# Tidying the semaphore waits and stage counters around the gate/up groups, the HGRN stage entry and the cross-attention entry, with an added depth assertion

A Trainium2 kernel in raw Bass, reviewed for correctness before it was run.

## The reference

~~~python
import math
import jax, jax.numpy as jnp
from jax import lax
import numpy as np
D_MODEL = 1024
BATCH = 1
SEQ = 512
DEPTH = 2
MEM_LEN = 256
N_EVEN = (DEPTH + 1) // 2
N_ODD = DEPTH // 2
MIX_WIDTH = D_MODEL
EPS = 1e-6
Q_BLOCK = 128
HGRN_DIM = 128
HGRN_WIDTH = MIX_WIDTH // 2
HGRN_HEADS = HGRN_WIDTH // HGRN_DIM
HGRN_CHUNK = 64
DIFF_WIDTH = MIX_WIDTH - HGRN_WIDTH
DIFF_HEADS = 4
DIFF_V_DIM = DIFF_WIDTH // DIFF_HEADS
DIFF_QK_DIM = DIFF_V_DIM // 2
FOX_WIDTH = MIX_WIDTH // 2
FOX_HEADS = 8
FOX_DIM = FOX_WIDTH // FOX_HEADS
CONV_CH = MIX_WIDTH - FOX_WIDTH
CONV_WIDTH = 31
XATTN_HEADS = 4
XATTN_DIM = D_MODEL // XATTN_HEADS
D_FF = 2816
EVEN_IN = 4 * HGRN_WIDTH + 3 * DIFF_WIDTH
EVEN_SPLITS = [HGRN_WIDTH, 2 * HGRN_WIDTH, 3 * HGRN_WIDTH, 4 * HGRN_WIDTH,
               4 * HGRN_WIDTH + DIFF_WIDTH, 4 * HGRN_WIDTH + 2 * DIFF_WIDTH]
ODD_IN = 3 * FOX_WIDTH + FOX_HEADS + 2 * CONV_CH
ODD_SPLITS = [FOX_WIDTH, 2 * FOX_WIDTH, 3 * FOX_WIDTH, 3 * FOX_WIDTH + FOX_HEADS,
              3 * FOX_WIDTH + FOX_HEADS + CONV_CH]
kernel_name = "hybrid_hgrn2_diffattn_fox_conformer_trunk"
def rms_norm(x, g):
    xf = x.astype(jnp.float32)
    y = xf * lax.rsqrt(jnp.mean(xf * xf, axis=-1, keepdims=True) + EPS)
    return (y * g.astype(jnp.float32)).astype(x.dtype)
def layer_norm(x, g, b):
    xf = x.astype(jnp.float32)
    mu = jnp.mean(xf, axis=-1, keepdims=True)
    var = jnp.mean(jnp.square(xf - mu), axis=-1, keepdims=True)
    y = (xf - mu) * lax.rsqrt(var + EPS) * g.astype(jnp.float32) + b.astype(jnp.float32)
    return y.astype(x.dtype)
def swiglu(x, w_gate, w_up, w_down):
    return (jax.nn.silu(x @ w_gate) * (x @ w_up)) @ w_down
def to_heads(t, n_heads):
    b, s, _ = t.shape
    return t.reshape(b, s, n_heads, -1).transpose(0, 2, 1, 3)
def from_heads(t):
    b, n, s, d = t.shape
    return t.transpose(0, 2, 1, 3).reshape(b, s, n * d)
def alibi_slopes(n):
    return jnp.asarray(2.0 ** (-8.0 * np.arange(1, n + 1) / n), jnp.float32)
def causal_block_attention(q, k, v, bias_fn):
    seq = q.shape[2]
    scale = q.shape[-1] ** -0.5
    outs = []
    for blk in range(seq // Q_BLOCK):
        q0, q1 = blk * Q_BLOCK, (blk + 1) * Q_BLOCK
        logits = jnp.einsum('bgtd,bgsd->bgts', q[:, :, q0:q1], k[:, :, :q1]).astype(jnp.float32) * scale
        logits = logits + bias_fn(q0, q1)
        t_pos = jnp.arange(q0, q1)[:, None]
        s_pos = jnp.arange(q1)[None, :]
        logits = jnp.where(s_pos <= t_pos, logits, -jnp.inf)
        p = jax.nn.softmax(logits, axis=-1).astype(v.dtype)
        outs.append(jnp.einsum('bgts,bgsv->bgtv', p, v[:, :, :q1]))
    return jnp.concatenate(outs, axis=2)
def hgrn2_mixer(q, f_logit, inp, gate, lb, norm_g):
    f32 = jnp.float32
    bsz, seq, _ = q.shape
    lbh = jnp.maximum(lb.astype(f32), 0.0).reshape(HGRN_HEADS, 1, HGRN_DIM)
    z = to_heads(f_logit.astype(f32), HGRN_HEADS)
    logf = jnp.logaddexp(jnp.log(lbh), jnp.log1p(-lbh) + jax.nn.log_sigmoid(z))
    k = -jnp.expm1(logf)
    qh = to_heads(q.astype(f32), HGRN_HEADS)
    vh = to_heads(inp.astype(f32), HGRN_HEADS)
    nc = seq // HGRN_CHUNK
    def chunks(t):
        return t.reshape(bsz, HGRN_HEADS, nc, HGRN_CHUNK, -1).transpose(2, 0, 1, 3, 4)
    causal = jnp.tril(jnp.ones((HGRN_CHUNK, HGRN_CHUNK), bool))[:, :, None]
    def step(state, xs):
        qc, kc, vc, lfc = xs
        b = jnp.cumsum(lfc, axis=-2)
        decay = jnp.exp(jnp.where(causal, b[..., :, None, :] - b[..., None, :, :], -jnp.inf))
        scores = jnp.einsum('bhtd,bhsd,bhtsd->bhts', qc, kc, decay)
        o = (jnp.einsum('bhts,bhsv->bhtv', scores, vc)
             + jnp.einsum('bhtd,bhdv->bhtv', qc * jnp.exp(b), state))
        b_end = b[..., -1:, :]
        state = (jnp.exp(b_end)[..., 0, :, None] * state
                 + jnp.einsum('bhsd,bhsv->bhdv', kc * jnp.exp(b_end - b), vc))
        return state, o
    s0 = jnp.zeros((bsz, HGRN_HEADS, HGRN_DIM, HGRN_DIM), f32)
    _, o = lax.scan(step, s0, (chunks(qh), chunks(k), chunks(vh), chunks(logf)))
    o = o.transpose(1, 0, 3, 2, 4).reshape(bsz, seq, HGRN_HEADS, HGRN_DIM)
    o = rms_norm(o, norm_g.reshape(HGRN_HEADS, HGRN_DIM))
    o = o.reshape(bsz, seq, HGRN_WIDTH) * jax.nn.silu(gate.astype(f32))
    return o.astype(q.dtype)
def diff_attention(q, k, v, lam_p, norm_g, layer_idx):
    f32 = jnp.float32
    bsz, seq, _ = q.shape
    def split_maps(t):
        return t.reshape(bsz, seq, 2 * DIFF_HEADS, DIFF_QK_DIM).transpose(0, 2, 1, 3)
    vh = jnp.repeat(to_heads(v, DIFF_HEADS), 2, axis=1)
    slopes = jnp.repeat(alibi_slopes(DIFF_HEADS), 2)
    def alibi(q0, q1):
        t_pos = jnp.arange(q0, q1, dtype=f32)[:, None]
        s_pos = jnp.arange(q1, dtype=f32)[None, :]
        return -slopes[None, :, None, None] * (t_pos - s_pos)
    o = causal_block_attention(split_maps(q), split_maps(k), vh, alibi)
    o = o.reshape(bsz, DIFF_HEADS, 2, seq, DIFF_V_DIM).astype(f32)
    lam_init = 0.8 - 0.6 * math.exp(-0.3 * layer_idx)
    lp = lam_p.astype(f32)
    lam = jnp.exp(jnp.sum(lp[0] * lp[1])) - jnp.exp(jnp.sum(lp[2] * lp[3])) + lam_init
    o = o[:, :, 0] - lam * o[:, :, 1]
    o = rms_norm(o.transpose(0, 2, 1, 3), norm_g.reshape(DIFF_HEADS, DIFF_V_DIM)) * (1.0 - lam_init)
    return o.reshape(bsz, seq, DIFF_WIDTH).astype(q.dtype)
def even_mixer(hn, w_in, w_out, lb, hgrn_g, lam_p, diff_g, layer_idx):
    proj = hn @ w_in
    a_q, a_f, a_i, a_g, b_q, b_k, b_v = jnp.split(proj, EVEN_SPLITS, axis=-1)
    ya = hgrn2_mixer(a_q, a_f, a_i, a_g, lb, hgrn_g)
    yb = diff_attention(b_q, b_k, b_v, lam_p, diff_g, layer_idx)
    return jnp.concatenate([ya, yb], axis=-1) @ w_out
def odd_mixer(hn, w_in, w_out, f_bias, conv_w, conv_b, ln_g, ln_b):
    f32 = jnp.float32
    proj = hn @ w_in
    c_q, c_k, c_v, c_f, d_a, d_g = jnp.split(proj, ODD_SPLITS, axis=-1)
    logf = jax.nn.log_sigmoid(c_f.astype(f32) + f_bias.astype(f32))
    cum_f = jnp.cumsum(logf, axis=1).transpose(0, 2, 1)
    def forget_bias(q0, q1):
        return cum_f[:, :, q0:q1, None] - cum_f[:, :, None, :q1]
    yc = from_heads(causal_block_attention(to_heads(c_q, FOX_HEADS), to_heads(c_k, FOX_HEADS),
                                           to_heads(c_v, FOX_HEADS), forget_bias))
    u = d_a * jax.nn.sigmoid(d_g)
    conv = lax.conv_general_dilated(u, conv_w[:, None, :].astype(u.dtype), window_strides=(1,),
                                    padding=[(CONV_WIDTH - 1, 0)],
                                    dimension_numbers=('NWC', 'WIO', 'NWC'),
                                    feature_group_count=CONV_CH) + conv_b.astype(u.dtype)
    yd = jax.nn.silu(layer_norm(conv, ln_g, ln_b))
    return jnp.concatenate([yc.astype(hn.dtype), yd.astype(hn.dtype)], axis=-1) @ w_out
def cross_attention(hn, mem, mem_g, w_q, w_kv, w_o):
    q = to_heads(hn @ w_q, XATTN_HEADS)
    k, v = jnp.split(rms_norm(mem, mem_g) @ w_kv, 2, axis=-1)
    kh, vh = to_heads(k, XATTN_HEADS), to_heads(v, XATTN_HEADS)
    logits = jnp.einsum('bhtd,bhsd->bhts', q, kh).astype(jnp.float32) * (XATTN_DIM ** -0.5)
    p = jax.nn.softmax(logits, axis=-1).astype(vh.dtype)
    return from_heads(jnp.einsum('bhts,bhsv->bhtv', p, vh)) @ w_o
def setup_inputs(seed: int = 0) -> dict:
    key = jax.random.key(seed)
    ks = jax.random.split(key, 32)
    f32 = jnp.float32
    def nrm(k, shape, scale):
        return scale * jax.random.normal(k, shape, f32)
    def gain(k, shape):
        return 1.0 + 0.02 * jax.random.normal(k, shape, f32)
    return {
        "x": nrm(ks[0], (BATCH, SEQ, D_MODEL), 1.0),
        "mem": nrm(ks[1], (BATCH, MEM_LEN, D_MODEL), 1.0),
        "ffn_norm_pre": gain(ks[2], (DEPTH, 2, D_MODEL)),
        "ffn_norm_post": gain(ks[3], (DEPTH, 2, D_MODEL)),
        "ffn_w_gate": nrm(ks[4], (DEPTH, 2, D_MODEL, D_FF), D_MODEL ** -0.5),
        "ffn_w_up": nrm(ks[5], (DEPTH, 2, D_MODEL, D_FF), D_MODEL ** -0.5),
        "ffn_w_down": nrm(ks[6], (DEPTH, 2, D_FF, D_MODEL), D_FF ** -0.5),
        "mix_norm_pre": gain(ks[7], (DEPTH, D_MODEL)),
        "mix_norm_post": gain(ks[8], (DEPTH, D_MODEL)),
        "even_w_in": nrm(ks[9], (N_EVEN, D_MODEL, EVEN_IN), D_MODEL ** -0.5),
        "even_w_out": nrm(ks[10], (N_EVEN, MIX_WIDTH, D_MODEL), MIX_WIDTH ** -0.5),
        "hgrn_lb_logits": nrm(ks[11], (N_EVEN, HGRN_WIDTH), 0.5),
        "hgrn_norm_g": gain(ks[12], (N_EVEN, HGRN_WIDTH)),
        "diff_lambda": nrm(ks[13], (N_EVEN, 4, DIFF_QK_DIM), 0.1),
        "diff_norm_g": gain(ks[14], (N_EVEN, DIFF_WIDTH)),
        "odd_w_in": nrm(ks[15], (N_ODD, D_MODEL, ODD_IN), D_MODEL ** -0.5),
        "odd_w_out": nrm(ks[16], (N_ODD, MIX_WIDTH, D_MODEL), MIX_WIDTH ** -0.5),
        "fox_f_bias": 2.0 + nrm(ks[17], (N_ODD, FOX_HEADS), 0.1),
        "conv_w": nrm(ks[18], (N_ODD, CONV_WIDTH, CONV_CH), CONV_WIDTH ** -0.5),
        "conv_b": nrm(ks[19], (N_ODD, CONV_CH), 0.02),
        "conv_ln_g": gain(ks[20], (N_ODD, CONV_CH)),
        "conv_ln_b": nrm(ks[21], (N_ODD, CONV_CH), 0.02),
        "xattn_norm_pre": gain(ks[22], (DEPTH, D_MODEL)),
        "xattn_norm_post": gain(ks[23], (DEPTH, D_MODEL)),
        "mem_norm_g": gain(ks[24], (DEPTH, D_MODEL)),
        "xattn_w_q": nrm(ks[25], (DEPTH, D_MODEL, D_MODEL), D_MODEL ** -0.5),
        "xattn_w_kv": nrm(ks[26], (DEPTH, D_MODEL, 2 * D_MODEL), D_MODEL ** -0.5),
        "xattn_w_o": nrm(ks[27], (DEPTH, D_MODEL, D_MODEL), D_MODEL ** -0.5),
    }
def reference(x, mem, ffn_norm_pre, ffn_norm_post, ffn_w_gate, ffn_w_up, ffn_w_down,
              mix_norm_pre, mix_norm_post,
              even_w_in, even_w_out, hgrn_lb_logits, hgrn_norm_g, diff_lambda, diff_norm_g,
              odd_w_in, odd_w_out, fox_f_bias, conv_w, conv_b, conv_ln_g, conv_ln_b,
              xattn_norm_pre, xattn_norm_post, mem_norm_g, xattn_w_q, xattn_w_kv, xattn_w_o):
    lb_all = jnp.cumsum(jax.nn.softmax(hgrn_lb_logits.astype(jnp.float32), axis=0), axis=0)
    lb_all = lb_all - lb_all[0]
    def half_ffn(h, l, j):
        y = swiglu(rms_norm(h, ffn_norm_pre[l, j]), ffn_w_gate[l, j], ffn_w_up[l, j], ffn_w_down[l, j])
        return h + 0.5 * rms_norm(y, ffn_norm_post[l, j])
    h = x
    for l in range(DEPTH):
        h = half_ffn(h, l, 0)
        hn = rms_norm(h, mix_norm_pre[l])
        if l % 2 == 0:
            e = l // 2
            y = even_mixer(hn, even_w_in[e], even_w_out[e], lb_all[e], hgrn_norm_g[e],
                           diff_lambda[e], diff_norm_g[e], l)
        else:
            o = l // 2
            y = odd_mixer(hn, odd_w_in[o], odd_w_out[o], fox_f_bias[o], conv_w[o], conv_b[o],
                          conv_ln_g[o], conv_ln_b[o])
        h = h + rms_norm(y, mix_norm_post[l])
        y = cross_attention(rms_norm(h, xattn_norm_pre[l]), mem, mem_norm_g[l],
                            xattn_w_q[l], xattn_w_kv[l], xattn_w_o[l])
        h = h + rms_norm(y, xattn_norm_post[l])
        h = half_ffn(h, l, 1)
    return h
_drawn_inputs = setup_inputs
def setup_inputs(seed=0):
    import zlib
    import numpy as np
    out = dict(_drawn_inputs(seed))
    spreads = {}
    factors = {'ffn_norm_post': 3.301,
     'mix_norm_post': 3.229,
     'hgrn_norm_g': 6.443,
     'diff_lambda': 5.752,
     'diff_norm_g': 4.855,
     'fox_f_bias': 64.0,
     'conv_b': 4.166,
     'conv_ln_g': 32.907,
     'conv_ln_b': 32.947,
     'xattn_norm_pre': 3.721,
     'xattn_norm_post': 3.747}
    for name, (base, spread) in spreads.items():
        noise = np.random.default_rng([zlib.crc32(name.encode()), seed]).standard_normal(out[name].shape)
        drawn = base * np.exp(spread * noise) if base else spread * noise
        out[name] = __import__('jax').numpy.asarray(drawn.astype(out[name].dtype))
    for name, factor in factors.items():
        out[name] = (out[name] * factor).astype(out[name].dtype)
    return out
~~~

## The kernel before

This version passed the check below.

Parts that the change does not touch are left out, as marked.

~~~python
import math
from collections import Counter
import numpy as np
import concourse.bass as bass
from concourse import mybir
D = 1024
SEQ = 512
MEM = 256
FF = 2816
DEPTH = 2
P = 128
KT = D // P
TT = SEQ // P
MT = MEM // P
EPS = 1e-6
GC = 512
PK = 2
RAW_SLOTS = 4
SPLIT_SLOTS = 4
LOOKAHEAD = 3
HEAD = 128
FOX_HEADS = 8
CONV_W = 31
CONV_T = 4
FF_PASSES = ((0, 6), (6, 5))
NEG = -1e30
FFN_PRE, FFN_POST, MIX_PRE, MIX_POST, X_PRE, X_POST = 0, 32, 64, 80, 96, 112
MEM_G, HGRN_G, DIFF_G, CONV_B, LN_G, LN_B, CONV_TAPS = 128, 144, 148, 152, 156, 160, 164
N_VEC = CONV_TAPS + CONV_W * CONV_T
def stages():
    out = []
    def ffn(l, j):
        for n, (g0, ng) in enumerate(FF_PASSES):
            out.append(("gate_up", l, (j, n), ng, KT // PK))
            out.append(("down", l, (j, n), 2, ng))
    for l in range(DEPTH):
        ffn(l, 0)
        out.append(("even_in", l, None, 7, 4) if l % 2 == 0 else ("odd_in", l, None, 6, 4))
        out.append(("mix_out", l, None, 2, 4))
        out.append(("kv", l, None, 4, 4))
        out.append(("xq", l, None, 2, 4))
        out.append(("xo", l, None, 2, 4))
        ffn(l, 1)
    return out
EVEN_COLS = [("a_f", 512), ("a_q", 0), ("a_g", 1536), ("a_i", 1024), ("b_q", 2048), ("b_k", 2560), ("b_v", 3072)]
ODD_COLS = [("d_a", 1544), ("d_g", 2056), ("c_f", 1536), ("c_q", 0), ("c_k", 512), ("c_v", 1024)]
TOKEN_MAJOR = ("a_i", "b_v", "c_v")
DIFF_STEPS = [(h, b) for h in range(4) for b in range(TT)]
FOX_STEPS = [(h, b) for h in range(4) for b in range(TT)]
X_STEPS = [(h, b) for h in range(2) for b in range(TT)]
LEVELS = [64, 32, 16, 8, 4, 2, 1]
CROSS = [(1, 0), (2, 1), (3, 2), (2, 0), (3, 1), (3, 0)]
def build(nc, A, out):
    f32, f32r, bf16, i8 = mybir.dt.float32, mybir.dt.float32r, mybir.dt.bfloat16, mybir.dt.int8
    ALU, ACT, AX = mybir.AluOpType, mybir.ActivationFunctionType, mybir.AxisListType
    MUL, ADD, SUB = ALU.mult, ALU.add, ALU.subtract
    LAM_INIT = 0.8 - 0.6 * math.exp(-0.3 * 0)
    FLOAT = 4
    top = [(int(nc.sbuf_base) + 511) // 512 * 512]
    def place(name, shape, dt=f32, at=None, size=FLOAT):
        n = (int(np.prod(shape[1:])) * size + 31) // 32 * 32
        if at is None:
            at = top[0]
            top[0] += n
        assert at + n <= nc.sbuf_usable_end, (name, at + n - nc.sbuf_usable_end)
        return nc.alloc_sbuf_tensor_at(name, shape, dt, offset=at)
    NB = 4 * SEQ
# ... lines 68 to 131 left out
    UN = CONV_T * (U0 + SEQ)
# ... lines 133 to 146 left out
    PS = nc.alloc_psum_tensor("ps", [P, 8, 512], f32)
    flat = lambda t: t.rearrange("p a b -> p (a b)")
    blocks_of = lambda b0, b1: PS[:, b0:b1, :].rearrange("p a (b j) -> p (a b) j", j=P)
    def sem(name):
        return nc.alloc_semaphore(name)
# ... lines 152 to 164 left out
    var_ready, rstd_ready, diag_ready, spread_ready, spread_used = map(sem, (
        "var_ready", "rstd_ready", "diag_ready", "spread_ready", "spread_used"))
    gate_scaled, up_scaled, gate_silu, product_ready, mid_hi_ready, mid_lo_ready = map(sem, (
        "gate_scaled", "up_scaled", "gate_silu", "product_ready", "mid_hi_ready", "mid_lo_ready"))
    y_ready, proj_ready, v_ready, y_mixed = map(sem, ("y_ready", "proj_ready", "v_ready", "y_mixed"))
    scores_ready, negmax_ready, exp_done, probs_ready = map(sem, (
        "scores_ready", "negmax_ready", "exp_done", "probs_ready"))
# ... lines 172 to 180 left out
    STAGES = stages()
    total_pieces = sum(ng * n for _, _, _, ng, n in STAGES) - 3 * (DEPTH // 2)
    def group_pieces(kind, g, n):
        return 1 if kind == "odd_in" and ODD_COLS[g][0] == "c_f" else n
# ... lines 185 to 188 left out
    def from_h(kind, arg):
        return kind in ("even_in", "odd_in", "xq") or (kind == "gate_up" and arg[1] == 0)
    def gain_of(kind, l, arg):
        return {"even_in": MIX_PRE, "odd_in": MIX_PRE, "xq": X_PRE}[kind] + l * KT if kind != "gate_up" else \
            FFN_PRE + (2 * l + arg[0]) * KT
    def ends_sublayer(kind, arg):
        return kind in ("mix_out", "xo") or (kind == "down" and arg[1] == 1)
    def post_gain(kind, l, arg):
        return {"mix_out": MIX_POST, "xo": X_POST}[kind] + l * KT if kind != "down" else \
# ... lines 198 to 200 left out
    class Engine:
        def __init__(self, eng, chain):
            self.eng, self.chain = eng, chain
            self.made, self.seen, self.last = Counter(), Counter(), None
            self.piece = self.group = 0
        def run(self, ins, s=None, n=1):
# ... lines 207 to 212 left out
        def await_(self, s, n=1):
            self.seen[s.name] += n
            self.eng.wait_ge(s, self.seen[s.name])
        def release_banks(self):
            self.eng.wait_ge(*self.last).then_inc(bank_free[self.group % 2], 1)
# ... lines 218 to 222 left out
    def _(sp):
# ... lines 224 to 266 left out
        piece = 0
        for kind, l, arg, ng, np_ in STAGES:
            if kind == "gate_up":
                j, n = arg
# ... lines 271 to 282 left out
            for g in range(ng):
                for kp in range(group_pieces(kind, g, np_)):
                    if kind == "down":
                        j, n = arg
# ... lines 287 to 298 left out
                    piece += 1
        assert piece == total_pieces
        for t in range(TT):
            sp.wait_ge(y_mixed, KT + 2 * (t + 1))
# ... lines 303 to 305 left out
    def _(pool):
        E = Engine(pool, pool_step)
# ... lines 308 to 349 left out
        products = 0
        for kind, l, arg, ng, np_ in STAGES:
            if from_h(kind, arg):
                power(TT)
            if kind == "gate_up":
                def multiply(n):
                    pool.wait_ge(gate_silu, n)
                    pool.wait_ge(up_scaled, n)
                    g.tensor_tensor(up[:], gate[:], up[:], MUL).then_inc(product_ready, 1)
                first = straight_groups(ng)
                for q in range(first):
# ... lines 361 to 373 left out
    def _(act):
        E = Engine(act, scalar_step)
# ... lines 376 to 397 left out
        def input_from_y(ready=None):
            for k in range(KT):
                if ready is not None:
                    E.await_(ready)
                E.run(a(xhi[:, k, :], y[:, k, :], ACT.Copy), xhi_ready)
# ... lines 403 to 406 left out
        def attention(n_steps, nk_of, scale, n_blocks, o_copy):
            t0, o0 = E.seen[probsT_ready.name], E.seen[o_ready.name]
            for i in range(n_steps + 2):
                if i < n_steps:
# ... lines 411 to 436 left out
        for p in range(LOOKAHEAD):
            split(p)
        mids = 0
        for kind, l, arg, ng, np_ in STAGES:
            base_piece = E.piece
            early = from_h(kind, arg)
# ... lines 443 to 451 left out
            if kind == "gate_up":
                def body(base, g, n, tile, skip_split=False):
                    for kp in range(4):
                        if not (skip_split and kp == 0):
                            split(base + kp + LOOKAHEAD, g)
                    act.wait_ge(gate_scaled, n)
                    a(gate[:], gate[:], ACT.Silu).then_inc(gate_silu, 1)
                    act.wait_ge(product_ready, n)
                    a(mid_hi[:, tile, :], up[:], ACT.Copy).then_inc(mid_hi_ready, 1)
                first = straight_groups(ng)
                for q in range(first):
                    body(base_piece + 4 * q, 0, mids + q + 1, slice(2 * q, 2 * q + 2), early and q == 0)
                with act.Fori(0, (ng - first) // 2) as i:
                    for q in range(2):
                        body(base_piece + 4 * (first + q), 2 * i, mids + first + q + 1 + 2 * i,
                             bass.ds(2 * (first + q) + 4 * i, 2))
                mids += ng
                E.made[mid_hi_ready.name] = mids
                E.last = (mid_hi_ready, mids)
                E.piece += 4 * ng
                E.group += ng
                continue
            for g in range(ng):
                for kp in range(group_pieces(kind, g, np_)):
                    if early and g == 0 and kp == 0:
                        E.piece += 1
# ... lines 478 to 481 left out
                if kind in ("mix_out", "xo", "down"):
# ... lines 483 to 486 left out
                    else:
                        E.seen[y_ready.name] += 4
                elif name in TOKEN_MAJOR:
                    dst = {"a_i": a_v, "b_v": b_v, "c_v": c_v}[name]
                    E.group_done()
                    for t in range(TT):
                        E.run(a(dst[:, t, :], PS[:, bank + t, :], ACT.Copy, scale=rstd_in[:, t:t + 1]), v_ready)
                    E.release_banks()
                elif kind == "kv" and g >= 2:
                    E.group_done()
                    E.run(a(x_v[:, :, (g - 2) * GC:(g - 1) * GC], PS[:, bank:bank + MT, :], ACT.Copy), v_ready)
                    E.release_banks()
                else:
# ... lines 500 to 559 left out
    def _(dve):
        E = Engine(dve, vector_step)
        v = nc.vector
        def split(base, g=0):
            slot = base % RAW_SLOTS
            dve.wait_ge(hi_made, base + 1 + 4 * g)
            v.tensor_tensor(flat(wlo[:, slot]), flat(raw[:, slot]), flat(whi[:, slot]).bitcast(f32),
                            SUB).then_inc(lo_made, 1)
# ... lines 568 to 599 left out
        def close_sublayer(kind, l, arg, bank, next_gain):
# ... lines 601 to 606 left out
            for k in range(KT):
# ... lines 608 to 610 left out
                E.run(v.scalar_tensor_tensor(out=h[:, k, :], in0=y[:, k, :], scalar=vec[:, gain + k:gain + k + 1],
                                             in1=h[:, k, :], op0=MUL, op1=ADD), h_ready)
                if k >= 1 and next_gain is not None:
                    input_lo(k - 1, next_gain)
            if next_gain is not None:
                input_lo(KT - 1, next_gain)
        def attention(n_steps, nk_of, scale, differential, meanwhile=None):
            for i in range(n_steps + 1):
                if i < n_steps:
# ... lines 620 to 624 left out
                    E.run(v.tensor_scalar(negmax[:, i % 2, :], negmax[:, i % 2, :], scale, None, MUL), negmax_ready)
                if meanwhile is not None:
                    meanwhile(2)
                if i >= 1:
# ... lines 629 to 639 left out
                    else:
                        E.run(v.tensor_scalar(p0, p0, recip[:, j, 0:1], None, MUL), probs_ready)
                        E.run(v.tensor_scalar(p1, p1, recip[:, j, 1:2], None, MUL), probs_ready)
        dve.wait_ge(small_loaded, 32)
        E.run(v.tensor_tensor(lam_in[:, 0:4:2, :], lam_in[:, 0:4:2, :], lam_in[:, 1:4:2, :], MUL))
        E.own()
# ... lines 646 to 660 left out
        E.await_(rstd_ready)
        for t in range(MT):
            E.run(v.tensor_scalar(mem_in[:, t, :], mem_in[:, t, :], rstd[:, t:t + 1], None, MUL), mem_scaled)
        E.await_(transposed)
        E.run(v.tensor_copy(memT[:].rearrange("p a b -> p (a b)"), flat(PS[:, 4:8, :])), memT_ready)
        E.await_(tables_ready)
        E.run(v.tensor_copy(head_sel[:], head_sel_f[:]))
        E.run(v.tensor_scalar(alibi[:], position[:], slope[:, 0:1], None, MUL))
        E.own()
        dve.wait_ge(*E.last).then_inc(lo_made, RAW_SLOTS)
        def conv_steps():
            for c in range(CONV_T):
                for w in range(CONV_W):
                    tap = vec[:, CONV_TAPS + CONV_T * w + c:CONV_TAPS + CONV_T * w + c + 1]
                    if w == 0:
                        E.run(v.tensor_scalar(conv[:, c, :], u[:, c, 0:SEQ], tap,
                                              vec[:, CONV_B + c:CONV_B + c + 1], MUL, ADD))
                    else:
                        E.own()
                        E.run(v.scalar_tensor_tensor(out=conv[:, c, :], in0=u[:, c, w:w + SEQ], scalar=tap,
                                                     in1=conv[:, c, :], op0=MUL, op1=ADD),
                              conv_ready if w == CONV_W - 1 else None)
                    yield
        conv_left = conv_steps()
        def convolve(n):
            for _ in range(n):
                next(conv_left, None)
        for p in range(LOOKAHEAD):
            split(p)
        for k in range(KT):
            input_lo(k, FFN_PRE)
        mids = 0
        for n_stage, (kind, l, arg, ng, np_) in enumerate(STAGES):
            base_piece = E.piece
            stats = from_h(kind, arg)
            other = 4 * ((E.group + 1) % 2)
            if kind == "gate_up":
                def body(base, g, n, tile, with_stats=False, bank=0):
                    for kp in range(4):
                        split(base + kp + LOOKAHEAD, g)
                        if kp == 0 and with_stats:
                            input_stats(other)
                    if with_stats:
                        input_spread(other)
                    dve.wait_ge(pieces_used, base + 4 + SPLIT_SLOTS + 4 * g)
                    dve.wait_ge(product_ready, n - 1)
                    v.tensor_tensor(gate[:], PS[:, bank:bank + 2, :],
                                    rsb[:].unsqueeze(1).broadcast_to([P, 2, SEQ]), MUL).then_inc(gate_scaled, 1)
                    dve.wait_ge(mid_lo_ready, n - 1)
                    v.tensor_tensor(up[:], PS[:, bank + 2:bank + 4, :],
                                    rsb[:].unsqueeze(1).broadcast_to([P, 2, SEQ]), MUL).then_inc(up_scaled, 1)
                    dve.wait_ge(up_scaled, n).then_inc(bank_free[bank // 4], 1)
                    dve.wait_ge(mid_hi_ready, n)
                    v.tensor_tensor(mid_lo[:, tile, :], up[:], mid_hi[:, tile, :].bitcast(f32),
                                    SUB).then_inc(mid_lo_ready, 1)
                first = straight_groups(ng)
                for q in range(first):
                    body(base_piece + 4 * q, 0, mids + q + 1, slice(2 * q, 2 * q + 2), stats and q == 0,
                         4 * ((E.group + q) % 2))
                with dve.Fori(0, (ng - first) // 2) as i:
                    for q in range(2):
                        body(base_piece + 4 * (first + q), 2 * i, mids + first + q + 1 + 2 * i,
                             bass.ds(2 * (first + q) + 4 * i, 2), False, 4 * ((E.group + first + q) % 2))
                mids += ng
                E.last = (mid_lo_ready, mids)
                E.piece += 4 * ng
                E.group += ng
                continue
            if kind == "mix_out":
                memory_lo(l)
            first_bank = 4 * (E.group % 2)
            if kind == "odd_in":
                E.run(v.memset(u[:, :, 0:U0], 0.0))
            for g in range(ng):
                bank = 4 * (E.group % 2)
                name = column_name(kind, g)
                for kp in range(group_pieces(kind, g, np_)):
                    split_next()
                    if stats and g == 0 and kp == 0:
                        input_stats(other)
                    if kind == "odd_in" and g >= 3:
                        convolve(5)
                if stats and g == 0:
                    input_spread(other)
                if kind in ("down", "mix_out", "xo"):
                    E.group_done()
                    for c in range(4):
                        k = 4 * g + c
                        if kind == "down" and arg[1] == 1:
                            E.run(v.tensor_tensor(y[:, k, :], PS[:, bank + c, :], y[:, k, :], ADD), y_ready)
                        else:
                            E.run(v.tensor_copy(y[:, k, :], PS[:, bank + c, :]), y_ready)
                    E.release_banks()
                elif name in TOKEN_MAJOR or (kind == "kv" and g >= 2):
                    pass
                elif name == "c_f":
                    E.group_done()
                    E.run(v.tensor_tensor(c_z[:, 0, :], PS[0:FOX_HEADS, bank, :], rsb[0:FOX_HEADS, :], MUL))
                    E.release_banks()
                    E.run(v.tensor_scalar(c_z[:, 0, :], c_z[:, 0, :], fbias[:, 0:1], None, ADD), proj_ready)
                    E.await_(softplus_ready)
                    E.run(v.scalar_tensor_tensor(out=c_z[:, 0, :], in0=c_z[:, 0, :], scalar=0.0,
                                                 in1=c_z[:, 1, :], op0=ALU.min, op1=SUB))
                    E.own()
                    E.run(v.tensor_tensor_scan(c_z[:, 2, :], ones[0:FOX_HEADS, 0:1].broadcast_to([FOX_HEADS, SEQ]),
                                               c_z[:, 0, :], 0.0, MUL, ADD))
                    E.own()
                    E.run(v.tensor_scalar(c_z[:, 0, :], c_z[:, 2, :], -8.0, None, MUL), cum_ready)
                    E.await_(cum_hi_ready)
                    E.run(v.tensor_tensor(cum_lo[:], c_z[:, 0, :], cum_hi[:].bitcast(f32), SUB), cum_lo_ready)
                else:
                    E.group_done()
                    if kind == "kv":
                        E.run(v.tensor_copy(x_k[:, 4 * g:4 * g + 4, :], PS[:, bank:bank + 4, 0:MEM]), proj_ready)
                    else:
                        dst = {"a_f": a_b, "a_q": a_q, "a_g": a_g, "b_q": b_q, "b_k": b_k, "d_g": sg,
                               "c_q": c_q, "c_k": c_k}.get(name)
                        dst = dst[:] if dst is not None else u[:, :, U0:] if name == "d_a" else \
                            x_q[:, 4 * g:4 * g + 4, :]
                        E.run(v.tensor_tensor(dst, PS[:, bank:bank + 4, :],
                                              rsb[:].unsqueeze(1).broadcast_to([P, 4, SEQ]), MUL), proj_ready)
                    E.release_banks()
                    if name == "a_f":
                        E.await_(softplus_ready)
                        E.run(v.scalar_tensor_tensor(out=logf[:], in0=a_b[:], scalar=0.0, in1=soft[:],
                                                     op0=ALU.min, op1=SUB))
                        E.own()
                        for hd in range(4):
                            for t in range(TT):
                                tok = slice(t * P, (t + 1) * P)
                                E.run(v.tensor_tensor_scan(a_b[:, hd, tok], ones[:], logf[:, hd, tok], 0.0, MUL, ADD))
                    if name == "d_g":
                        E.await_(sigmoid_ready)
                        E.run(v.tensor_tensor(u[:, :, U0:], u[:, :, U0:], sg[:], MUL))
                        E.own()
                E.group += 1
            if kind == "even_in":
                E.group_done()
                E.await_(v_ready, 0)
                E.run(v.memset(scoresT[:], 0.0))
                bflat = flat(a_b[:])
                def halves(t, L):
                    t = t.rearrange("p (b r j) -> p b r j", r=2, j=L)
                    return t[:, :, 0, :], t[:, :, 1, :]
                def level_sub(n):
                    L = LEVELS[n]
                    nb = 4 * SEQ // (2 * L)
                    left, right = halves(bflat, L)
                    ref = left[:, :, L - 1:L].broadcast_to([P, nb, L])
                    if n >= 2:
                        dve.wait_ge(level_scores, n - 1)
                    dl, dr = halves(lv[:, n % 2, :], L)
                    E.run(v.tensor_tensor(dl, ref, left, SUB))
                    E.run(v.tensor_tensor(dr, right, ref, SUB), level_diff)
                def level_mul(n):
                    L = LEVELS[n]
                    E.await_(level_exp)
                    dl, dr = halves(lv[:, n % 2, :], L)
                    kl, _ = halves(flat(a_k[:]), L)
                    _, qr = halves(flat(a_q[:]), L)
                    E.run(v.tensor_tensor(dl, dl, kl, MUL))
                    E.run(v.tensor_tensor(dr, dr, qr, MUL), level_ready)
                def level_merge(n):
                    E.await_(level_scores)
                    if n:
                        dve.wait_ge(level_merged, n)
                    E.run(v.copy_predicated(scoresT[:], level_mask[:, n, :].unsqueeze(1).broadcast_to([P, 16, P]),
                                            blocks_of(4 * (n % 2), 4 * (n % 2) + 4)), level_merged)
                n_levels = len(LEVELS)
                level_sub(0)
                for n in range(n_levels):
                    if n + 1 < n_levels:
                        level_sub(n + 1)
                    level_mul(n)
                    if n >= 1:
                        level_merge(n - 1)
                level_merge(n_levels - 1)
                level_merge(n_levels)
                b4 = a_b[:].rearrange("p h (t j) -> p (h t) j", j=P)
                E.run(v.tensor_tensor(lv[:, 1, :].rearrange("p (t j) -> p t j", j=P),
                                      b4[:, :, P - 1:P].broadcast_to([P, 16, P]), b4, SUB), level_diff)
                E.await_(decay_ready, 3)
                E.run(v.tensor_tensor(lv[:, 0, :], lv[:, 0, :], flat(a_q[:]), MUL))
                E.run(v.tensor_tensor(lv[:, 1, :], lv[:, 1, :], flat(a_k[:]), MUL))
# ... lines 845 to 903 left out
    def _(pe):
        E = Engine(pe, None)
# ... lines 906 to 927 left out
        def attention(n_steps, qk, blocks, pv):
            e0, c0, o0 = E.seen[exp_done.name], E.seen[probsT_copied.name], E.seen[o_copied.name]
            def scores(i):
                if i >= 2:
# ... lines 932 to 934 left out
            for i in range(n_steps):
# ... lines 936 to 948 left out
                E.run(pv(i, PS[:, 6 + i % 2, :]), o_ready)
            E.seen[exp_done.name] = e0 + 2 * n_steps
            E.seen[probsT_copied.name] = c0 + n_steps
            E.seen[o_copied.name] = o0 + n_steps
            pe.wait_ge(exp_done, e0 + 2 * n_steps)
            pe.wait_ge(o_copied, o0 + n_steps)
# ... lines 955 to 979 left out
        T = nc.tensor.transpose
# ... lines 981 to 997 left out
            for t in range(MT):
                last = T(memo[:, k, t * P:(t + 1) * P], mem_in[:, t, k * P:(k + 1) * P], ident[:])
        E.run(last, transposed)
        pe.wait_ge(transposed, E.made[transposed.name]).then_inc(pieces_used, SPLIT_SLOTS)
        E.await_(memT_ready)
        mids = 0
        for kind, l, arg, ng, np_ in STAGES:
            stats = from_h(kind, arg)
            if kind != "kv" and (stats or kind in ("mix_out", "xo")):
                E.seen[xlo_ready.name] += KT
            x_ready = E.seen[xlo_ready.name] - KT
            if kind == "kv":
                E.seen[m_lo_ready.name] += KT
            if kind == "gate_up":
                def body(base, g, group, n, with_stats=False):
                    bank = 4 * (group % 2)
                    for kp in range(4):
                        weights(base + kp, g)
                        if kp == 0:
                            pe.wait_ge(bank_free[group % 2], group // 2 + n)
                        pe.wait_ge(xlo_ready, x_ready + 2 * kp + 2)
                        slot = (base + kp) % SPLIT_SLOTS
                        feature_major(slot, kp, 4, bank, xhi, xlo, lambda a_, b_: 2 * a_ + b_).then_inc(pieces_used, 1)
                        if with_stats and kp == 2:
                            input_sums(group)
                        if with_stats and kp == 3:
                            spread(4 * ((group + 1) % 2) + 1)
                            unread[(group + 1) % 2] = True
                def input_sums(group):
                    wait_banks(group + 1)
                    for k in range(KT):
                        E.await_(h_squared)
                        last = column_sums(4 * ((group + 1) % 2), 0, y[:, k, :], k == 0, k == KT - 1)
                    E.run(last, h_summed)
                first = straight_groups(ng)
                for q in range(first):
                    wait_banks(E.group + q)
                    body(E.piece + 4 * q, 0, E.group + q, 0, stats and q == 0)
                with pe.Fori(0, (ng - first) // 2) as i:
                    for q in range(2):
                        body(E.piece + 4 * (first + q), 2 * i, E.group + first + q, i)
                E.piece += 4 * ng
                E.group += ng
                continue
            if kind == "down":
                m0 = mids
                mids += ng * 0 + np_
            for g in range(ng):
                wait_banks(E.group)
                bank = 4 * (E.group % 2)
                other = 4 * ((E.group + 1) % 2)
                name = column_name(kind, g)
                n_kp = group_pieces(kind, g, np_)
                for kp in range(n_kp):
                    weights(E.piece)
                    slot = E.piece % SPLIT_SLOTS
                    if kind == "down":
                        pe.wait_ge(mid_lo_ready, m0 + kp + 1)
                        last = feature_major(slot, kp, n_kp, bank, mid_hi, mid_lo, lambda a_, b_: 2 * a_ + b_)
                    elif kind == "kv":
                        pe.wait_ge(m_lo_ready, E.seen[m_lo_ready.name])
                        last = feature_major(slot, kp, 4, bank, m_hi, m_lo, lambda a_, b_: 2 * a_ + b_, MEM) \
                            if g < 2 else token_major(slot, kp, 4, bank, m_hi, m_lo, MT)
                    else:
                        pe.wait_ge(xlo_ready, x_ready + (KT if name == "c_f" else 2 * kp + 2))
                        last = forget_gates(slot, bank) if name == "c_f" else \
                            token_major(slot, kp, 4, bank, xhi, xlo, TT) if name in TOKEN_MAJOR else \
                            feature_major(slot, kp, 4, bank, xhi, xlo, lambda a_, b_: 2 * a_ + b_)
                    last.then_inc(pieces_used, 1)
                    E.piece += 1
                    if stats and g == 0 and kp == 2:
                        wait_banks(E.group + 1)
                        for k in range(KT):
                            E.await_(h_squared)
                            last = column_sums(other, 0, y[:, k, :], k == 0, k == KT - 1)
                        E.run(last, h_summed)
                    if stats and g == 0 and kp == 3:
                        spread(other + 1)
                        unread[(E.group + 1) % 2] = True
                    if ends_sublayer(kind, arg) and g == 1 and kp == 2:
                        for c in range(4):
                            E.await_(ring_squared)
                            E.run(column_sums(other, 0, ring[:, E.made[ring_summed.name] % 4, :], c == 0, False),
                                  ring_summed)
                E.group += 1
            if ends_sublayer(kind, arg):
                for c in range(4):
                    E.await_(ring_squared)
                    E.run(column_sums(other, 0, ring[:, E.made[ring_summed.name] % 4, :], False, c == 3), ring_summed)
                spread(bank + 1)
                unread[bank // 4] = True
            if kind == "even_in":
# ... lines 1090 to 1138 left out
                for half in range(2):
                    for t in range(4):
                        E.await_(ring_squared)
                        E.run(column_sums(0, 16 * half + 4 * t, ring[:, E.made[ring_summed.name] % 4, :], True, True),
                              ring_summed)
                    for t in range(4):
                        spread(1 + t)
            if kind == "odd_in":
                for q in range(2):
                    wait_banks(E.group + q)
                E.await_(cum_lo_ready)
                def qk(i):
                    pair, qb = i // TT, i % TT
                    nk = (qb + 1) * P
                    for m in range(2):
                        o = PS[:, 2 * (i % 2) + m, :]
                        r = slice(64 * m, 64 * m + 64)
                        sel = head_sel[:, 2 * pair + m, :]
                        mm(o[:, 0:nk], c_q[r, pair, qb * P:nk], c_k[r, pair, 0:nk], start=True, stop=False)
                        mm(o[:, 0:nk], sel, cum_lo[:, 0:nk], start=False, stop=False)
                        mm(o[:, 0:nk], sel, cum_hi[:, 0:nk], start=False, stop=False)
                        last = mm(o[:, qb * P:nk], ident_bf[:], causal_neg[:], start=False, stop=True)
                    return last
                def pv(i, o):
                    pair, qb = i // TT, i % TT
                    for m in range(2):
                        c = (2 * pair + m) * 64
                        for kt in range(qb + 1):
                            last = mm(o[64 * m:64 * m + 64, 0:P], c_v[:, kt, c:c + 64],
                                      probsT[:, m * (qb + 1) + kt, :], start=kt == 0, stop=kt == qb)
                    return last
                attention(16, qk, lambda i: [(m, kt) for m in range(2) for kt in range(i % TT + 1)], pv)
                E.await_(conv_ready, CONV_T)
                for c in range(CONV_T):
                    last = column_sums(0, 0, conv[:, c, :], c == 0, c == CONV_T - 1)
                E.run(last, conv_summed)
                spread(1)
                for c in range(CONV_T):
                    E.await_(ring_squared)
                    E.run(column_sums(0, TT, ring[:, E.made[ring_summed.name] % 4, :], c == 0, c == CONV_T - 1),
                          ring_summed)
                spread(2)
            if kind == "xq":
                for q in range(2):
                    wait_banks(E.group + q)
                E.seen[v_ready.name] += 0
                def qk(i):
                    pair, qb = i // TT, i % TT
                    for m in range(2):
                        for kt in range(2):
                            ft = 2 * (2 * pair + m) + kt
                            last = mm(PS[:, 2 * (i % 2) + m, 0:MEM], x_q[:, ft, qb * P:(qb + 1) * P], x_k[:, ft, :],
                                      start=kt == 0, stop=kt == 1)
                    return last
                def pv(i, o):
                    pair = i // TT
                    for m in range(2):
                        for half in range(2):
                            n = 2 * m + half
                            c = (4 * pair + n) * P
                            for kt in range(MT):
                                last = mm(o[:, n * P:(n + 1) * P], x_v[:, kt, c:c + P], probsT[:, 2 * m + kt, :],
                                          start=kt == 0, stop=kt == MT - 1)
                    return last
                attention(8, qk, lambda i: [(m, kt) for m in range(2) for kt in range(MT)], pv)
        pe.wait_ge(h_ready, KT * (1 + 4 * DEPTH))
        for t in range(TT):
            for i in range(2):
                for k in range(4):
                    last = T(PS[:, 2 * t + i, k * P:(k + 1) * P], h[:, 4 * i + k, t * P:(t + 1) * P], ident[:])
                E.run(last, transposed)
    block_ctx.__exit__(None, None, None)
INPUTS = ["x", "mem", "ffn_norm_pre", "ffn_norm_post", "ffn_w_gate", "ffn_w_up", "ffn_w_down",
          "mix_norm_pre", "mix_norm_post", "even_w_in", "even_w_out", "hgrn_norm_g", "diff_lambda",
          "diff_norm_g", "odd_w_in", "odd_w_out", "fox_f_bias", "conv_w", "conv_b", "conv_ln_g", "conv_ln_b",
          "xattn_norm_pre", "xattn_norm_post", "mem_norm_g", "xattn_w_q", "xattn_w_kv", "xattn_w_o"]
def kernel(**inputs):
    import concourse.bacc as bacc
    from concourse.bass_utils import run_bass_kernel_spmd
    nc = bacc.Bacc("TRN2", target_bir_lowering=False, num_devices=1)
    arrays, tensors = {}, {}
    for name in INPUTS:
        a = np.ascontiguousarray(inputs[name])
        arrays[name + "_dram"] = a
        tensors[name] = nc.dram_tensor(name + "_dram", a.shape, mybir.dt.from_np(a.dtype), kind="ExternalInput").ap()
    out = nc.dram_tensor("out_dram", (1, SEQ, D), mybir.dt.float32, kind="ExternalOutput").ap()
    build(nc, tensors, out)
    r = run_bass_kernel_spmd(nc, [arrays], core_ids=[0])
    return r.results[0]["out_dram"]
~~~

## The change

The change removes synchronisation and bookkeeping that does nothing. The Vector engine no longer waits for a count of zero before the very first gate/up group or at the start of the HGRN work, and the Tensor engine drops an addition of zero to its record of `v_ready`. The counter update for the down stages is written plainly as one assignment. An assertion records that the kernel is built for exactly one even layer.

~~~diff
--- before.py
+++ after.py
@@ -7,8 +7,9 @@
 SEQ = 512
 MEM = 256
 FF = 2816
 DEPTH = 2
+assert (DEPTH + 1) // 2 == 1
 P = 128
 KT = D // P
 TT = SEQ // P
 MT = MEM // P
@@ -702,12 +703,15 @@
                             input_stats(other)
                     if with_stats:
                         input_spread(other)
                     dve.wait_ge(pieces_used, base + 4 + SPLIT_SLOTS + 4 * g)
-                    dve.wait_ge(product_ready, n - 1)
+                    started = not isinstance(n, int) or n > 1
+                    if started:
+                        dve.wait_ge(product_ready, n - 1)
                     v.tensor_tensor(gate[:], PS[:, bank:bank + 2, :],
                                     rsb[:].unsqueeze(1).broadcast_to([P, 2, SEQ]), MUL).then_inc(gate_scaled, 1)
-                    dve.wait_ge(mid_lo_ready, n - 1)
+                    if started:
+                        dve.wait_ge(mid_lo_ready, n - 1)
                     v.tensor_tensor(up[:], PS[:, bank + 2:bank + 4, :],
                                     rsb[:].unsqueeze(1).broadcast_to([P, 2, SEQ]), MUL).then_inc(up_scaled, 1)
                     dve.wait_ge(up_scaled, n).then_inc(bank_free[bank // 4], 1)
                     dve.wait_ge(mid_hi_ready, n)
@@ -795,9 +799,8 @@
                         E.own()
                 E.group += 1
             if kind == "even_in":
                 E.group_done()
-                E.await_(v_ready, 0)
                 E.run(v.memset(scoresT[:], 0.0))
                 bflat = flat(a_b[:])
                 def halves(t, L):
                     t = t.rearrange("p (b r j) -> p b r j", r=2, j=L)
@@ -1039,10 +1042,9 @@
                 E.piece += 4 * ng
                 E.group += ng
                 continue
             if kind == "down":
-                m0 = mids
-                mids += ng * 0 + np_
+                m0, mids = mids, mids + np_
             for g in range(ng):
                 wait_banks(E.group)
                 bank = 4 * (E.group % 2)
                 other = 4 * ((E.group + 1) % 2)
@@ -1180,9 +1182,8 @@
                 spread(2)
             if kind == "xq":
                 for q in range(2):
                     wait_banks(E.group + q)
-                E.seen[v_ready.name] += 0
                 def qk(i):
                     pair, qb = i // TT, i % TT
                     for m in range(2):
                         for kt in range(2):
~~~

## The check

The check is the build for the chip, then a run in the instruction-level simulator with its race detector on. The run must end, and the outputs must be finite and agree with the reference within bounds. The ways it can end:

A. it passes
B. a data race: two accesses to the same memory (SBUF, PSUM or DRAM) that nothing orders, a PSUM bank conflict among them
C. a semaphore race: a wait that different increments can meet, or an increment or clear that is not ordered with a wait and can change what the wait sees
D. deadlock or hang: instructions wait on each other for ever, whether the build finds the cycle, the simulator stops, or the run times out
E. NaN or inf turns up in an output or on the way
F. wrong values: finite, but they differ from the reference by more than the check allows
G. a read of memory that was never written or still holds another tile's data, or an access out of bounds
H. the build refuses the kernel: no space, an operand or instruction that the hardware rules do not allow, or a check of the builder such as low-precision accumulation
I. the chip stops the program with an error

## The review, before the run

**First gate/up group on the Vector engine.** This is the only edit that removes waits from a hot path, so it carries the most risk.
- `gate` and `up` are written by the Vector engine. `gate` is rewritten in place by the Scalar engine's Silu, and `up` is rewritten by the Pool multiply.
- The protection against reuse is `dve.wait_ge(product_ready, n - 1)` for `gate` and `dve.wait_ge(mid_lo_ready, n - 1)` for `up`.
- With `started = not isinstance(n, int) or n > 1`, both waits vanish only when `n` is the Python integer 1.
- In the straight part `n = mids + q + 1`, and `mids` starts at 0 and grows by `ng` per gate_up stage. So `n` is 1 only at the first group of the first pass. The dropped waits there were `>= 0`, which any semaphore value meets and which order nothing.
- At `q = 1` of that pass `n` is 2, and both waits stay at 1. The second pass starts at `n = 7`, and its waits stay at 6.

**Loop trips.** Inside `dve.Fori`, `n` is `mids + first + q + 1 + 2 * i`, built on the loop value. It is not an `int`, so the first operand is true and the comparison `n > 1` is never evaluated on a runtime value. Both waits are emitted in the loop body. If the loop value were an integer, `n` would still be above 1 whenever `first >= 1`. If `first` were 0, only `n = 1` would lose its waits, and they would be for zero.

**What still orders the first group.**
- The PSUM banks are read after `dve.wait_ge(pieces_used, base + 4 + SPLIT_SLOTS + 4 * g)`, which is kept.
- `rsb` comes from `input_spread(other)`, whose body is not shown. The removed waits were at count zero and could not have ordered that write. Later first groups use the same call with waits that are also unrelated to `rsb`.
- The two scaling instructions now sit back to back. They write `gate` and `up` and read different PSUM banks, and each has one SBUF tensor input. The two-input quadrant hang described on the Trainium skill's VectorE page therefore has no candidate here.
- The increments on `gate_scaled`, `up_scaled`, `bank_free` and `mid_lo_ready` are untouched, so every consumer's count still matches.

**HGRN entry.** `E.await_(v_ready, 0)` added 0 to this engine's record and waited for the recorded value.
- The only even_in stage at `DEPTH = 2` is at layer 0, after the ffn stages alone. The token-major branch on the Vector engine is `pass`, so its record of `v_ready` is 0 there and the wait was for `>= 0`.
- The following `v.memset(scoresT[:], 0.0)` still comes after `E.group_done()`.
- The value data `a_v` is not read by the visible Vector code in this block; matmul consumers depend on the Tensor engine's own waits.

**Tensor engine, down stages.** The old code set `m0 = mids` and then `mids += ng * 0 + np_`, which adds `np_`. The new tuple assignment evaluates its right side first, so `m0` is the old value and `mids` grows by `np_`. The sequence is `m0 = 0, 6, 11, 17, ...`, because `np_` is 6 and then 5 per ffn. It agrees with the Vector engine's `mids += ng` for gate_up groups, so `pe.wait_ge(mid_lo_ready, m0 + kp + 1)` is unchanged.

**Tensor engine, xq.** `E.seen[v_ready.name] += 0` emitted no instruction. `seen` is a `Counter`, so a missing key reads as 0 afterwards. Ordering of `x_v` still runs through `wait_banks`, because the Scalar engine releases a bank by waiting on `self.last`, its last evacuation.

**Assertion.** `(2 + 1) // 2` is 1, and `DEPTH` is defined on the line above.

**Layouts, dtypes and numerics.** No operand, shape, address or arithmetic changes. No instruction that moves or computes data is added, removed or reordered within an engine.

**Least trust.** The `started` test deserves the least, because dropping those waits in the loop would let `gate` be overwritten while the Pool engine still reads it. The short-circuit on the type closes that.

Chances: A 97%, B 0.8%, C 0.5%, D 0.5%, E 0.2%, F 0.3%, G 0.2%, H 0.4%, I 0.1%.

Forecast: A

## The result

The version passed the check.

## Which parts matter

Each of these was run through the same check:

- the change without its part at lines 11 to 11 (from `P = 128`) of the kernel before: passed the check
- the change without its part at lines 706 to 709 (from `dve.wait_ge(product_ready, n - 1)`) of the kernel before: passed the check
- the change without its part at lines 799 to 799 (from `E.await_(v_ready, 0)`) of the kernel before: passed the check

## Why

Every wait that was removed had a target of zero, as far as the printed lines show, and no computing instruction was added, removed or moved within an engine.

**First gate/up group, Vector engine.** The two waits are skipped only when `n` is the Python integer 1. In the straight part `n` is `mids + q + 1`, and `mids` starts at 0, so this happens once, at `q = 0` of the first pass. Both old targets were `n - 1 = 0`, which is met at once and orders nothing. At the second group `n` is 2 and both waits remain. The second pass starts with `mids = 6`, so its first group has `n = 7`.

**Loop bodies.** In `dve.Fori`, `n` contains `2 * i`. If that is not a Python `int`, `not isinstance(n, int)` is true, `n > 1` is never evaluated, and both waits are built. The type of `i` and the body of `straight_groups` are not printed. The passing result is consistent with this reading but does not prove the type.

**Reuse of `gate` and `up`.** Later groups are protected twice for `gate`. The last wait in the body of group `n - 1` is `dve.wait_ge(mid_hi_ready, n)`, taken at that group's own number. The Scalar engine makes that increment only after `act.wait_ge(product_ready, n)`. So the Pool multiply of the previous group is finished before the Vector engine starts the next one, even without the kept `product_ready` wait.

The `mid_lo_ready` wait is different. It keeps the write of `up` behind the Vector engine's own subtraction, which reads `up`; without it, between two groups of one pass, the printed lines leave only queue order between them. Dropping either wait for `n > 1` is not run.

**Down counter, Tensor engine.** The right side of `m0, mids = mids, mids + np_` is evaluated first, so `m0` runs 0, 6, 11, 17 and so on. This matches `mids += ng` on the Vector engine, whose passes have 6 and 5 groups.

A small slip here would hang. If `mids` were advanced before `m0` was taken, the Tensor engine's first piece of the first down stage would wait for `mid_lo_ready >= 7`. The seventh increment comes from the Vector engine's first group of the next gate/up stage, later in code order. That group needs `pieces_used` from Tensor engine work behind the blocked wait. This slip is not run.

**HGRN entry.** `E.await_(v_ready, 0)` adds nothing and waits for the recorded count. Nothing visible in the Vector engine's code raises that record; its token-major branch is `pass`. On the printed lines the count is therefore 0.

**Cross-attention entry.** `E.seen[v_ready.name] += 0` built no instruction, and a missing `Counter` key reads as 0.

**Assertion.** It evaluates to `1 == 1`. `INPUTS` has no `hgrn_lb_logits`, and the reference subtracts `lb_all[0]`, so the lower bound is zero for the first even layer. That agrees with the kernel's plain `min` minus softplus form for `logf`. A second even layer would need the input. `LAM_INIT`, computed for layer 0 only, is another visible dependence on one even layer.

**What the runs decide.** The full change passed, the kernel before passed, and so did the change without the assertion, without the `started` part, and without the HGRN part. Each of these three parts is neutral for the check. Leaving out the down-counter part or the cross-attention part alone is not run.

## On a chip

No chip run is shown. The Trainium skill's VectorE page says that queue order alone does not make it safe for a Vector instruction to read what the one directly before it wrote, and names a semaphore as one remedy; the code shows that the skipped waits had target zero, so on that reading the change opens no new exposure of this kind. Whatever exposure the unchanged lines carry, a simulator pass leaves open.

## The review in hindsight

The forecast was right. The deciding step was counting `n` and finding that "the dropped waits there were `>= 0`, which any semaphore value meets and which order nothing". The evaluation order of the tuple assignment was also worked out correctly.

One statement was wrong. The review said that "dropping those waits in the loop would let `gate` be overwritten while the Pool engine still reads it". It treated the `product_ready` wait as the only guard of `gate`. The last wait of the previous body is `dve.wait_ge(mid_hi_ready, n)`, and `act.wait_ge(product_ready, n)` precedes that increment, so `gate` is already ordered through the Scalar engine. Within a pass, the wait with no such cover from another engine on the printed lines is `mid_lo_ready`, on `up`. The error did not affect the forecast, because the waits stay in the loop.

The assertion was only evaluated. The review did not ask what in the kernel depends on one even layer, though the missing `hgrn_lb_logits` in `INPUTS` shows one such dependence.

## What to carry to other kernels

When a change drops semaphore waits, compute each dropped target with real numbers: a wait for zero orders nothing, but check that it carries no increment, as `dve.wait_ge(up_scaled, n).then_inc(...)` does here, before it goes. Where the same function builds both straight code and a loop body, check that the test for dropping cannot fire on the loop's runtime value. Before naming a remaining wait as the guard of a buffer, follow the other waits of the previous trip, since one of them may already imply it.
